# A change to a kernel

A Trainium2 kernel in raw Bass. Each change is traced through the code before it is run; then its result is given, and at the end why.

## The inputs

From the reference program:

~~~python
D_MODEL = 1024
BATCH = 1
SEQ = 256
DEPTH = 1
DEC_BATCH = 8
DEC_SEQ = 1
PAST_LEN = 2048
PAGE_SIZE = 128
POOL_WIDTH = D_MODEL // 2
POOL_GROUPS = 4
POOL_GROUP_DIM = POOL_WIDTH // POOL_GROUPS
POOL_WINDOWS = (2, 4, 8, 16)
POOL_HIST = max(POOL_WINDOWS) - 1
MLSTM_WIDTH = D_MODEL - POOL_WIDTH
MLSTM_HEADS = 4
HEAD_DIM = MLSTM_WIDTH // MLSTM_HEADS
CHUNK = 128
MIX_WIDTH = POOL_WIDTH + MLSTM_WIDTH
IN_COLS = POOL_WIDTH + 4 * MLSTM_WIDTH + 2 * MLSTM_HEADS
N_EXPERTS = 32
TOP_K = 4
D_FF = D_MODEL
SWIGLU_ALPHA = 1.702
SWIGLU_LIMIT = 7.0
MOE_BLOCK = 128
PLE_DIM = 256
DN_ALPHA = (2 * DEPTH) ** 0.25
DN_BETA = (8 * DEPTH) ** -0.25
LN_EPS = 1e-5
F32 = jnp.float32
kernel_name = 'hybrid_pool_mlstm_moe_deepnorm_step'
_drawn_inputs = setup_inputs
def setup_inputs(seed: int = 0) -> dict:
    key = jax.random.key(seed)
    ks = jax.random.split(key, 27)
    def nrm(k, shape, s):
        return s * jax.random.normal(k, shape, F32)
    H, dh = MLSTM_HEADS, HEAD_DIM
    return {
        'x_prompt': nrm(ks[0], (BATCH, SEQ, D_MODEL), 1.0),
        'x_sample': nrm(ks[1], (DEC_BATCH, DEC_SEQ, D_MODEL), 1.0),
        'state_pool': nrm(ks[2], (DEPTH, DEC_BATCH, POOL_HIST, POOL_WIDTH), 1.0),
        'state_mlstm_C': nrm(ks[3], (DEPTH, DEC_BATCH, H, dh, dh), 0.1),
        'state_mlstm_n': nrm(ks[4], (DEPTH, DEC_BATCH, H, dh), 0.1),
        'state_mlstm_m': nrm(ks[5], (DEPTH, DEC_BATCH, H), 0.5),
        'p_prompt': nrm(ks[6], (DEPTH, BATCH, SEQ, PLE_DIM), 1.0),
        'p_sample': nrm(ks[7], (DEPTH, DEC_BATCH, DEC_SEQ, PLE_DIM), 1.0),
        'w_in': nrm(ks[8], (DEPTH, D_MODEL, IN_COLS), D_MODEL ** -0.5),
        'b_i': nrm(ks[9], (DEPTH, H), 0.1),
        'b_f': jax.random.uniform(ks[10], (DEPTH, H), F32, 3.0, 6.0),
        'w_pool': nrm(ks[11], (DEPTH, POOL_GROUPS, POOL_GROUP_DIM, POOL_GROUP_DIM), POOL_GROUP_DIM ** -0.5),
        'pool_scale': 1.0 + nrm(ks[12], (DEPTH, POOL_WIDTH), 0.1),
        'mh_g': 1.0 + nrm(ks[13], (DEPTH, MLSTM_WIDTH), 0.1),
        'w_out': nrm(ks[14], (DEPTH, MIX_WIDTH, D_MODEL), DN_BETA * MIX_WIDTH ** -0.5),
        'ln1_g': 1.0 + nrm(ks[15], (DEPTH, D_MODEL), 0.1),
        'ln1_b': nrm(ks[16], (DEPTH, D_MODEL), 0.02),
        'w_router': nrm(ks[17], (DEPTH, D_MODEL, N_EXPERTS), D_MODEL ** -0.5),
        'b_router': nrm(ks[18], (DEPTH, N_EXPERTS), 0.01),
        'w_mlp1': nrm(ks[19], (DEPTH, N_EXPERTS, D_MODEL, 2 * D_FF), D_MODEL ** -0.5),
        'b_mlp1': nrm(ks[20], (DEPTH, N_EXPERTS, 2 * D_FF), 0.02),
        'w_mlp2': nrm(ks[21], (DEPTH, N_EXPERTS, D_FF, D_MODEL), DN_BETA * D_FF ** -0.5),
        'b_mlp2': nrm(ks[22], (DEPTH, N_EXPERTS, D_MODEL), 0.02),
        'ln2_g': 1.0 + nrm(ks[23], (DEPTH, D_MODEL), 0.1),
        'ln2_b': nrm(ks[24], (DEPTH, D_MODEL), 0.02),
        'w_ple': nrm(ks[25], (DEPTH, PLE_DIM, D_MODEL), DN_BETA * PLE_DIM ** -0.5),
        'w_ple_gate': nrm(ks[26], (DEPTH, D_MODEL, D_MODEL), D_MODEL ** -0.5),
    }
def setup_inputs(seed=0):
    import zlib
    import numpy as np
    out = dict(_drawn_inputs(seed))
    spreads = {}
    factors = {'b_router': 3.347, 'b_mlp1': 8.0, 'b_mlp2': 6.29, 'ln2_b': 2.974}
    for name, (base, spread) in spreads.items():
        noise = np.random.default_rng([zlib.crc32(name.encode()), seed]).standard_normal(out[name].shape)
        drawn = base * np.exp(spread * noise) if base else spread * noise
        out[name] = __import__('jax').numpy.asarray(drawn.astype(out[name].dtype))
    for name, factor in factors.items():
        out[name] = (out[name] * factor).astype(out[name].dtype)
    return out
~~~

## The kernel

This version passes the check below. Parts that the changes do not touch are left out, as marked.

~~~python
from contextlib import ExitStack
import numpy as np
import concourse.bass as bass
from concourse import mybir
F32 = mybir.dt.float32
BF16 = mybir.dt.bfloat16
I32 = mybir.dt.int32
U32 = mybir.dt.uint32
ALU = mybir.AluOpType
ACT = mybir.ActivationFunctionType
AX = mybir.AxisListType
P = 128
D = 1024
KD = D // P
SEQ = 256
SAMPLES = 8
TOK = SEQ + SAMPLES
CHUNKS = [(0, P), (P, P), (SEQ, SAMPLES)]
# ... lines 19 to 24 left out
EXPERTS = 32
# ... lines 26 to 28 left out
BLOCK = 64
PASSES = -(-TOK // BLOCK)
STEP = 4
TABLE = PASSES * EXPERTS + 2 * STEP
GTABLE = TABLE + 1
FAR = 16384.0
ALPHA = 2.0 ** 0.25
# ... lines 36 to 47 left out
C_ID, C_CAUSAL, C_BEFORE, C_ONES, C_SLOT = 0, 128, 256, 384, 512
# ... lines 49 to 58 left out
C_END = C_PLACE + TABLE
# ... lines 60 to 81 left out
def build(nc, consts, x_prompt, x_sample, state_pool, state_C, state_n, state_m, p_prompt, p_sample,
# ... lines 83 to 86 left out
    with ExitStack() as ctx:
        def sb(name, shape, dt=F32):
            return ctx.enter_context(nc.sbuf_tensor(name, shape, dt))
        sems = {}
        def sem(name):
            if name not in sems:
                sems[name] = ctx.enter_context(nc.semaphore(name))
            return sems[name]
        ctx.enter_context(nc.allow_non_contiguous_dma(reason="gate columns and small states"))
        ring = sb("ring", [P, SLOTS, SLOT])
        cst = sb("cst", [P, C_END])
# ... lines 98 to 109 left out
        ln1_row = pool_side[:, 0:D]
# ... lines 111 to 119 left out
        bank = [ctx.enter_context(nc.psum_tensor(f"bank{b}", [P, 512], F32)) for b in range(8)]
# ... lines 121 to 129 left out
        ident = cst[:, C_ID:C_ID + P]
        ones = cst[:, C_ONES:C_ONES + P]
        eps = cst[:, C_EPS:C_EPS + 1]
        xtok = xreg[:, 0:3 * D].rearrange("p (c d) -> p c d", c=3)
# ... lines 134 to 164 left out
        before16 = sb("before16", [P, P], BF16)[:, :]
        ones16 = sb("ones16", [P, P], BF16)[:, :]
        mask = sb("mask", [P, 3, EXPERTS], BF16)[:, :, :]
# ... lines 168 to 172 left out
        s_bn = stat[0:STATES, 16:22]
        s_mv = stat[0:STATES, 22:24]
        h_bn = sb("h_bn", [P, HEADS, 6])
# ... lines 176 to 182 stand in the diff
        ln1_cols = small[:, 142:158].rearrange("p (s k) -> p s k", s=2)
        ln1_shift = [stat[:, 58 + c:59 + c] for c in range(3)]
        sdiag = scol[0:STATES, 3, :]
        scq = sb("scq", [P, STATES])[:, :]
        ln1_rows_of_pairs = sb("ln1_rows_of_pairs", [P, 2, KD])[:, :, :]
        s_spread = small[0:2 * HEADS, 54:86]
        ukeep = sb("ukeep", [P, 4, HIST + SAMPLES])
        SMALL_OUTS = 8
# ... lines 191 to 215 left out
        pos_table = part(3 * TABLE).rearrange("p (c n) -> p c n", c=3)
        gate_table = part(3 * GTABLE).rearrange("p (c n) -> p c n", c=3)
        assert off[0] <= T_O * TOK
        onehot = part(3 * BLOCK).rearrange("p (c s) -> p c s", c=3)
        places = part(3 * 2 * EXPERTS).rearrange("p (c r e) -> p c r e", c=3, r=2)
        xgT = part(512).rearrange("p (q h s) -> p q h s", q=4, h=2)
# ... lines 222 to 229 left out
        early_wple = moe[:, glu_at + 512:glu_at + 512 + 2 * D].rearrange("p (k n) -> p k n", k=2)
        assert glu_at + 512 + 2 * D <= TILES * TOK
        early_p = hist_mix[:, 512:1024].rearrange("p (i k) -> p i k", i=2)
        early_pT = moe[:, glu_at:glu_at + 2 * (P + SAMPLES)].rearrange("p (k n) -> p k n", k=2)
        mix_flat = mixT[:, :, :].rearrange("p k n -> p (k n)")
        eout = mix_flat[:, 0:512]
        hotT = mix_flat[:, 512:512 + 2 * TOK].rearrange("p (b t) -> p b t", b=2)
        combine_in = mix_flat[:, 0:512 + 2 * TOK]
        embedded_rows = mix_flat[:, 1088:1088 + D]
        embedded_samples = hist_mix[:, 768:1024]
# ... lines 240 to 247 left out
        place_parts = sb("place_parts", [2 * EXPERTS, TOK], BF16)[:, :]
        far_row = place_parts[0:1, 0:3 * EXPERTS]
# ... lines 250 to 252 left out
        x1T = xT
# ... lines 254 to 277 left out
        def gate_out(c):
            return ring[:, 10 + c, 0:D]
# ... lines 280 to 285 stand in the diff
                      1: (bank[5][:, :], bank[0][:, 0:256], bank[2][:, 0:256])}
        PIECES = {0: (slice(0, 512), slice(512, 1024)), 1: (slice(0, 512), slice(512, 768), slice(768, 1024))}
# ... lines 288 to 292 left out
        before = [2 if s < 4 else 1 if s < 10 else 0 for s in range(SLOTS)]
        @block.sync
        def _(sp):
            for c in (0, 1, 2):
                t0, n = CHUNKS[c]
                src = x_prompt[0, t0:t0 + n, :] if c < 2 else x_sample[:, 0, :]
                sp.dma_start(xtok[0:n, c, :], src).then_inc(sem(f"x_in{c}"), 16)
# ... lines 300 to 311 left out
            sp.dma_start(cst[:, C_ID + P:C_END], consts[:, C_ID + P:C_END]).then_inc(sem("cst_in"), 16)
# ... lines 313 to 371 left out
            for c in range(2):
                sp.dma_start(xtok[:, c, :], x_prompt[0, c * P:(c + 1) * P, :]).then_inc(sem("x_again"), 16)
            sp.wait_ge(sem("rest_cleared"), 1)
            sp.dma_start(xtok[0:SAMPLES, 2, :], x_sample[:, 0, :]).then_inc(sem("x_again"), 16)
# ... lines 376 to 389 left out
            sp.dma_start(early_wple, w_ple[0].rearrange("(k p) n -> p k n", p=P)).then_inc(sem("ple_in"), 16)
            sp.wait_ge(sem("mix_ps"), 3)
# ... lines 392 to 394 left out
            sp.wait_ge(sem("mix_ps"), 5)
# ... lines 396 to 419 left out
            npass = sp.value_load(extra[0:1, 0:1], min_val=0, max_val=PASSES - 1) + 1
# ... lines 421 to 432 left out
            sp.dma_start(ring[:, 4, :].rearrange("p (k n) -> p k n", k=2),
                         w_ple[0].rearrange("(k p) n -> p k n", p=P)).then_inc(sem("ple_in"), 16)
# ... lines 435 to 455 left out
            sp.wait_ge(sem("small_out"), 16 * SMALL_OUTS)
        @block.tensor
        def _(pe):
# ... lines 459 to 553 left out
            def sample_rows(i):
# ... lines 555 to 559 left out
                pe.transpose(bank[6][0:STATES, i * HD:(i + 1) * HD], scol[:, i, :], ident).then_inc(sem("srow_ps"), 1)
# ... lines 561 to 616 left out
              .then_inc(sem("wsum_ps"), 1)
            project(19)
            pe.wait_ge(sem("terms_done"), 1)
# ... lines 620 to 625 stand in the diff
                    for k in ks:
                        w = ring[:, k // 2, :].rearrange("p (k n) -> p k n", k=2)
                        last = pe.matmul(banks[half][0:n, :], mixT[:, k, t0:t0 + n],
                                         w[:, k % 2, half * 512:half * 512 + 512], start=(k == 0), stop=(k == KD - 1))
                    if ks[-1] == KD - 1:
                        last.then_inc(sem("mix_ps"), 1)
            def turn_rows(c, half, ready):
                n = CHUNKS[c][1]
                pe.wait_ge(sem("rows_summed"), ready)
                b, at = TURNED[c][half]
                for k in range(4 if c < 2 else KD):
                    kk = 4 * half + k
                    width = n if c == 2 else P
                    last = pe.transpose(b[:, at + k * width:at + k * width + n],
                                        xtok[0:n, c, kk * P:(kk + 1) * P], ident[0:n, 0:n])
                last.then_inc(sem("x1T_ps"), 1)
            def router(c, done):
                t0, n = CHUNKS[c]
                pe.wait_ge(sem("x1T_done"), done)
                for k in range(KD):
                    q = k % 4
                    last = pe.matmul(logits_bank[c][32 * q:32 * q + EXPERTS, 0:n], wrout[:, k, :], x1T[:, k, t0:t0 + n],
                                     start=(k < 4), stop=(k >= 4))
                last.then_inc(sem("part_ps"), 1)
# ... lines 650 to 658 left out
            first, second = (bank[0], bank[1]), (bank[2], bank[5])
# ... lines 660 to 664 left out
            pe.transpose(bank[7][0:STATES, 0:P], scq, ident).then_inc(sem("scq_ps"), 1)
# ... lines 666 to 673 left out
            pe.transpose(bank[3][0:HEADS, 0:P], CT[:, :, HD], ident).then_inc(sem("cfin_ps"), 1)
# ... lines 675 to 691 left out
            last.then_inc(sem("mix_ps"), 1)
            pe.wait_ge(sem("pT_done"), 1)
            turn_rows(0, 0, 1)
            turn_rows(0, 1, 2)
            mix(1, second, range(4, KD), (0,))
            pe.wait_ge(sem("wsum_ready"), 2)
            router(0, 2)
            turn_rows(2, 0, 3)
# ... lines 700 to 745 stand in the diff
                        last = pe.matmul(bank[2][BLOCK * h:BLOCK * (h + 1), :], where, rows_, start=(c == 0), stop=(c == 2))
                last.then_inc(sem("gathered"), 1)
            def turn_places():
                pe.wait_ge(sem("passes_ready"), 1)
                for c, (t0, n) in enumerate(CHUNKS):
                    last = pe.transpose(bank[3][0:2 * EXPERTS, t0:t0 + n],
                                        places[0:n, c].rearrange("p r e -> p (r e)"), ident[0:n, 0:n])
                last.then_inc(sem("pos_ps"), 1)
# ... lines 754 to 779 left out
                    missing = 1 if closing and s == slot_of(0) else 0
                    pe.wait_ge(sem(f"slot{s}"), i4 * 12 + 16 * (before[s] + landings(u) - missing))
# ... lines 782 to 788 stand in the diff
                        col = FF * t + 512 * q
                        pe.matmul(bank[q][BLOCK * t:BLOCK * (t + 1), :], sel[:, j % 2, 0:BLOCK],
                                  bias_parts[:, col:col + 512], start=True, stop=False)
                def product(k, rows_, q):
                    for t in range(2):
                        col = FF * t + 512 * q
                        last = pe.matmul(bank[q][BLOCK * t:BLOCK * (t + 1), :], xgT[:, k % 4, k // 4, :],
                                         rows_[:, col:col + 512], start=False, stop=(k == KD - 1))
                    return last
                for k in range(KD):
# ... lines 799 to 804 stand in the diff
                    else:
                        landed(u, i4, closing)
                    if k == 5:
                        pe.wait_ge(sem("comb_read"), n * 3 + 3)
                    if k < KD - 2:
# ... lines 810 to 824 left out
                    elif k == 5:
                        combine(2, (j + 1) % 2)
# ... lines 827 to 833 stand in the diff
                if final_one:
                    for _ in range(2):
                        pe.matmul(bank[2][:, 0:384], ident, xtok[:, 0, 0:384], start=True, stop=True)
# ... lines 837 to 849 left out
                for k in range(8):
# ... lines 851 to 856 left out
                    for h in range(2):
                        last = pe.matmul(bank[4][BLOCK * h:BLOCK * (h + 1), :], aT[:, m, BLOCK * t:BLOCK * (t + 1)],
                                         w[:, k % 2, 512 * h:512 * h + 512], start=False, stop=(k == 7))
# ... lines 860 to 875 stand in the diff
            with pe.Fori(0, npass * EXPERTS - STEP, STEP) as n:
                for j in range(STEP):
                    expert(n + j, j)
            for j in range(STEP):
# ... lines 880 to 886 stand in the diff
            pe.wait_ge(sem("out_done"), npass * EXPERTS + 1)
            done = npass * (3 * EXPERTS)
            pe.wait_ge(sem("comb_read"), done + 1)
            pe.wait_ge(sem("hotT_done"), npass * EXPERTS)
            combine(0, (STEP - 1) % 2, LAST_BANKS[0])
            combine(2, (STEP - 1) % 2, LAST_BANKS[2])
            pe.wait_ge(sem("xg_copied"), npass * EXPERTS)
# ... lines 894 to 898 left out
            def embedding():
                for half in range(2):
# ... lines 901 to 903 left out
                    last.then_inc(sem("ple_ps"), 1)
            def turn_x2(c, before):
                n = CHUNKS[c][1]
                for half in range(2):
# ... lines 908 to 910 left out
                    for k in range(4):
                        kk = 4 * half + k
# ... lines 913 to 925 left out
            pe.wait_ge(sem("ple_in"), 32)
# ... lines 927 to 935 left out
            pe.wait_ge(sem("ple_done"), 5)
# ... lines 937 to 947 left out
        def _(dve):
            counts = {}
            def step(ins, name="dve_chain"):
                counts[name] = counts.get(name, 0) + 1
                ins.then_inc(sem(name), 1)
                dve.wait_ge(sem(name), counts[name])
            TT = dve.tensor_tensor
            TS = dve.tensor_scalar
            STT = dve.scalar_tensor_tensor
# ... lines 957 to 971 left out
            def more(ins, name="dve_chain"):
                counts[name] = counts.get(name, 0) + 1
                ins.then_inc(sem(name), 1)
# ... lines 975 to 1087 left out
            dve.engine_nop().then_inc(sem("vtok_done"), 1)
# ... lines 1089 to 1097 left out
            dve.wait_ge(sem("dve_chain"), counts["dve_chain"])
            dve.engine_nop().then_inc(sem("num_done"), 1)
# ... lines 1100 to 1103 left out
            def head(c, num, dsum):
# ... lines 1105 to 1111 left out
                dve.wait_ge(sem("dve_chain"), counts["dve_chain"])
                for h in range(HEADS):
                    more(dve.bn_aggr(h_mv[:, h, :], h_bn[:, h, :]), "h_mv_ready")
                dve.wait_ge(sem("h_mv_ready"), counts["h_mv_ready"])
# ... lines 1116 to 1131 left out
            dve.memset(xtok[:, 2, 0:D // 2], 0.0).then_inc(sem("rest_cleared"), 1)
# ... lines 1133 to 1138 left out
            dve.wait_ge(sem("dve_chain"), counts["dve_chain"])
# ... lines 1140 to 1143 left out
            dve.wait_ge(sem("dve_chain"), counts["dve_chain"])
            dve.engine_nop().then_inc(sem("num_done"), 1)
# ... lines 1146 to 1150 left out
            dve.wait_ge(sem("dve_chain"), counts["dve_chain"])
# ... lines 1152 to 1166 left out
            for h in range(HEADS):
                ins = STT(mixT[:, 4 + h, SEQ:TOK],
                          bank[7][:, P:P + STATES].rearrange("p (b h) -> p h b", h=HEADS)[:, h, :], mhg[:, h:h + 1],
                          proj[:, T_O + h, SEQ:TOK], ALU.mult, ALU.mult)
# ... lines 1171 to 1181 stand in the diff
                step(dve.reciprocal(row_rstd[c][0:n, :], row_rstd[c][0:n, :]))
                step(TS(ln1_shift[c][0:n, :], row_mv[c][0:n, 0:1], row_rstd[c][0:n, :], -1.0, ALU.mult, ALU.mult),
                     "ln1_scale")
                more(STT(row_term[0:n, c, :], row_terms[0:n, 0:EXPERTS], ln1_shift[c][0:n, :],
                         row_terms[0:n, EXPERTS:2 * EXPERTS], ALU.mult, ALU.add))
            def residual(c, half, b):
# ... lines 1188 to 1193 stand in the diff
                dve.wait_ge(sem("dve_chain"), counts["dve_chain"])
                dve.wait_ge(sem("logits_ps"), i + 1)
                step(STT(logits[0:n, c, :], logits_bank[c][0:n, P:P + EXPERTS], row_rstd[c][0:n, :], row_term[0:n, c, :],
                         ALU.mult, ALU.add))
# ... lines 1198 to 1205 left out
            def peak_of(i):
                c = ORDER[i]
                n = CHUNKS[c][1]
                more(TS(peak[0:n, c:c + 1], top[0:n, c, 0:1], -1.0, None, ALU.mult), "top_ready")
            def gates_of(i):
                c = ORDER[i]
                n = CHUNKS[c][1]
                dve.wait_ge(sem("top_exp"), i + 1)
# ... lines 1214 to 1218 left out
            for half in range(2):
                dve.wait_ge(sem("mix_ps"), half + 1)
# ... lines 1221 to 1226 left out
            step(STT(x, x, ALPHA, mix2, ALU.mult, ALU.add), "rows_summed")
            for half in range(2):
                half_stats(2, half, x[:, 512 * half:512 * half + 512])
            moments(2, "row_mv")
            dve.wait_ge(sem("mix_ps"), 4)
            residual(1, 0, bank[2])
# ... lines 1233 to 1274 stand in the diff
                        s = slice(512 * h, 512 * h + 512)
                        ins = STT(total[:, c, s], ins_bank[h][:, :], gate_table[:, c, bass.ds(n, 1)], total[:, c, s],
                                  ALU.mult, ALU.add)
                else:
                    for h in range(2):
                        s = slice(P * h, P * h + P)
# ... lines 1281 to 1283 left out
            def expert(n, j, final_one=False):
# ... lines 1285 to 1287 left out
                dve.wait_ge(sem("gathered"), n + 1)
# ... lines 1289 to 1295 left out
                for q in range(2):
# ... lines 1297 to 1301 left out
                    TS(glu[:, q, :], hb[:, 0, :], LIMIT, None, ALU.min).then_inc(sem("halves_ready"), 1)
                    TS(lin[:, q, :], hb[:, 1, :], LIMIT, -LIMIT, ALU.min, ALU.max).then_inc(sem("halves_ready"), 1)
                    dve.wait_ge(sem("halves_ready"), n * 4 + 2 * q + 2)
                    STT(lin[:, q, :], lin[:, q, :], 1.0, glu[:, q, :], ALU.add, ALU.mult).then_inc(sem("h_read"), 1)
# ... lines 1306 to 1309 left out
                if not final_one:
                    hot_turned(n + 1, (j + 1) % 2)
                    turned(n + 1)
                dve.wait_ge(sem("comb_read"), n * 3 + 4)
# ... lines 1314 to 1344 stand in the diff
            for i in range(3):
                gates_of(i)
            begin_sum(total[:, 1, :], 1, "total_ready")
            dve.wait_ge(sem("passes_ready"), 1)
            npass = dve.value_load(extra[0:1, 0:1], min_val=0, max_val=PASSES - 1) + 1
# ... lines 1350 to 1356 left out
            def last_sum(c):
# ... lines 1358 to 1362 left out
                dve.engine_nop().then_inc(sem("comb_read"), 1)
# ... lines 1364 to 1380 left out
            def output(c, s, sig, embedded, rows=None):
# ... lines 1382 to 1384 left out
                dve.wait_ge(sem("ple_done"), embedded)
# ... lines 1386 to 1411 left out
        def _(act):
            act.dma_start(ident, consts[:, C_ID:C_ID + P]).then_inc(sem("x_in0"), 16)
# ... lines 1414 to 1430 left out
            act.copy(gate_parts, bank[6][:, 0:TOK]).then_inc(sem("gates_done"), 1)
            act.wait_ge(sem("gates_ps"), 2)
            act.wait_ge(sem("gate_in"), 48)
            act.activation(gates[:, :], bank[6][0:2 * HEADS, 0:TOK], ACT.Identity, bias=gbias).then_inc(sem("gates_done"), 1)
# ... lines 1435 to 1449 left out
            def bias_part(part_):
                r = slice(0, (3 - part_) * EXPERTS)
                act.copy(bias_parts[r, :], bsrc[r, :]).then_inc(sem("bias_cast"), 1)
# ... lines 1453 to 1466 left out
            for src, dst in ((s_gate[:, 0:1], S_DW), (s_col[S_INTER], S_SC)):
                act.activation(s_col[dst], src, ACT.Exp, bias=s_col[S_NM]).then_inc(sem("s_exp_done"), 1)
# ... lines 1469 to 1473 left out
            act.copy(ktok[:, 1], bank[5][:, :].rearrange("p (h d) -> p h d", h=HEADS)).then_inc(sem("ktok_done"), 1)
# ... lines 1475 to 1480 left out
            def root(out_, in_, name):
                act.activation(out_, in_, ACT.Sqrt, bias=eps[0:in_.shape[0], :]).then_inc(sem(name), 1)
# ... lines 1483 to 1489 left out
            act.copy(vtok[:, 1, :, 0:HD], bank[3][:, :].rearrange("p (h d) -> p h d", h=HEADS)).then_inc(sem("vtok_done"), 1)
# ... lines 1491 to 1496 left out
            act.copy(row_terms, bank[7][:, 0:2 * EXPERTS]).then_inc(sem("terms_done"), 1)
            empty_tile(19)
            act.wait_ge(sem("cfin_ps"), 1)
            act.copy(urow[:, :], bank[7][0:HIST + SAMPLES, :]).then_inc(sem("cfin_done"), 1)
# ... lines 1501 to 1506 left out
            act.copy(ncol_out[:, :], bank[3][0:HEADS, 0:P]).then_inc(sem("cfin_done"), 1)
            act.copy(Cfin, bank[4][:, :].rearrange("p (h d) -> p h d", h=HEADS)).then_inc(sem("cfin_done"), 1)
            def ln1_root(i, c):
                n = CHUNKS[c][1]
                act.wait_ge(sem("row_mv"), i + 1)
                root(row_rstd[c][0:n, :], row_mv[c][0:n, 1:2], "row_rstd")
            def ln1_rows(i, c, turned):
                n = CHUNKS[c][1]
                act.wait_ge(sem("ln1_scale"), i + 1)
                act.wait_ge(sem("x1T_ps"), turned)
                for half in range(2):
                    x = xtok[0:n, c, 512 * half:512 * half + 512]
                    act.activation(x, x, ACT.Identity, bias=ln1_shift[c][0:n, :], scale=row_rstd[c][0:n, :])\
                       .then_inc(sem("ln1_ready"), 1)
            def turned_rows(c, half, count):
                t0, n = CHUNKS[c]
                b, at = TURNED[c][half]
                ks, width = (4, P) if c < 2 else (KD, n)
                act.wait_ge(sem("x1T_ps"), count)
# ... lines 1526 to 1531 stand in the diff
                act.copy(LOGIT_PARTS[c], logits_bank[c][:, 0:CHUNKS[c][1]]).then_inc(sem("part_done"), 1)
            def top_exp(i):
                c = ORDER[i]
                n = CHUNKS[c][1]
                act.wait_ge(sem("top_ready"), i + 1)
                act.activation(weight[0:n, c, :], logits[0:n, c, :], ACT.Exp, bias=peak[0:n, c:c + 1])\
                   .then_inc(sem("top_exp"), 1)
            act.wait_ge(sem("pT_ps"), 1)
            act.wait_ge(sem("shT_done"), 1)
            act.copy(early_pT, bank[6][:, :].rearrange("p (k n) -> p k n", k=2)[:, :, 0:P + SAMPLES]).then_inc(sem("pT_done"), 1)
            ln1_root(0, 0)
            act.wait_ge(sem("mix_ps"), 3)
# ... lines 1544 to 1546 left out
            turned_rows(0, 0, 1)
            turned_rows(0, 1, 2)
            ln1_rows(0, 0, 2)
            parts_out(0)
            ln1_root(1, 2)
            turned_rows(2, 0, 3)
# ... lines 1553 to 1562 stand in the diff
            for half in range(2):
                act.dma_start(eout[BLOCK * half:BLOCK * half + 1, :], ln1_b[0:1, 512 * half:512 * half + 512])\
                   .then_inc(sem("ln1_in"), 16)
            def embedded_early(half):
                act.wait_ge(sem("ple_ps"), half + 2)
                act.copy(embedded_rows[:, 512 * half:512 * half + 512], EMBED_BANKS[1][half][:, :]).then_inc(sem("ple_done"), 1)
            embedded_early(0)
            for i in range(3):
                top_exp(i)
            def expert(n, j, final_one=False):
                for q in range(2):
                    act.wait_ge(sem("halves_ready"), n * 4 + 2 * q + 1)
                    act.activation(sig[:, q, :], glu[:, q, :], ACT.Sigmoid, scale=SIG).then_inc(sem("sig_ready"), 1)
                if not final_one:
                    act.wait_ge(sem("gathered"), n + 2)
                    act.copy(hist_mix[:, 0:512], bank[2][:, :]).then_inc(sem("xg_copied"), 1)
                act.wait_ge(sem("aT_ps"), n + 1)
                act.copy(aT, bank[3][:, :].rearrange("p (m s) -> p m s", m=4)).then_inc(sem("aT_done"), 1)
                act.wait_ge(sem("units_used"), n * UNITS + UNITS)
                act.copy(eout, bank[4][:, :]).then_inc(sem("out_done"), 1)
            act.wait_ge(sem("gathered"), 1)
            act.copy(hist_mix[:, 0:512], bank[2][:, :]).then_inc(sem("xg_copied"), 1)
            warm = stat[:, 57:58]
            act.activation(warm, eps, ACT.Sigmoid)
            embedded_early(1)
            act.wait_ge(sem("ple_done"), 3)
            act.nop().then_inc(sem("out_done"), 1)
            act.wait_ge(sem("gates_table"), 2)
            for q in range(1, 4):
                act.copy(gate_table[32 * q:32 * q + SAMPLES, 2, :], gate_table[0:SAMPLES, 2, :])\
# ... lines 1593 to 1598 left out
            act.wait_ge(sem("ple_ps"), 3)
            act.copy(part_high, xtok[0:SAMPLES, 2, :]).then_inc(sem("part_cast"), 1)
# ... lines 1601 to 1604 left out
            act.copy(part_mid, xtok[0:SAMPLES, 2, :]).then_inc(sem("part_cast"), 1)
            act.wait_ge(sem("part_cast"), 2)
            act.copy(sample_parts[32:32 + SAMPLES, :], part_mid).then_inc(sem("sample_moved"), 1)
            act.wait_ge(sem("part_rest"), 2)
            act.copy(sample_parts[0:SAMPLES, :], part_high).then_inc(sem("sample_moved"), 1)
            act.wait_ge(sem("sample_moved"), 11)
            act.wait_ge(sem("passes_ready"), 1)
            npass = act.value_load(extra[0:1, 0:1], min_val=0, max_val=PASSES - 1) + 1
# ... lines 1613 to 1619 left out
            act.copy(pT, P_BANK.rearrange("p (k t) -> p k t", k=2)).then_inc(sem("pT_done"), 1)
            act.activation(warm, eps, ACT.Sqrt)
            def last_root(i, c):
                n = CHUNKS[c][1]
                act.wait_ge(sem("row_mv"), i + 4)
# ... lines 1625 to 1633 left out
            def embedded():
                for half in range(2):
                    act.wait_ge(sem("ple_ps"), 4 + half)
                    act.copy(ring[:, 0, 512 * half:512 * half + 512], EMBED_BANKS[0][half][:, :]).then_inc(sem("ple_done"), 1)
# ... lines 1638 to 1646 left out
            act.wait_ge(sem("comb_read"), npass * (3 * EXPERTS) + 3)
# ... lines 1648 to 1656 left out
            for q in range(4):
                act.copy(ring[0:SAMPLES, 2, 256 * q:256 * q + 256], embedded_samples[32 * q:32 * q + SAMPLES, :])\
                   .then_inc(sem("ple_done"), 1)
# ... lines 1660 to 1666 left out
        def _(pool):
            chain = [0]
            def step(ins):
                chain[0] += 1
                ins.then_inc(sem("pool_chain"), 1)
                pool.wait_ge(sem("pool_chain"), chain[0])
# ... lines 1673 to 1676 left out
            for g, w in enumerate(WINDOWS):
# ... lines 1678 to 1686 left out
                first = window[:, src, 16:32]
# ... lines 1688 to 1698 left out
                pool.engine_nop().then_inc(sem("z_ready"), 1)
# ... lines 1700 to 1707 left out
            pool.engine_nop().then_inc(sem("scq_parts"), 1)
# ... lines 1709 to 1714 left out
            pool.engine_nop().then_inc(sem("wr_ready"), 1)
# ... lines 1716 to 1721 left out
            pool.engine_nop().then_inc(sem("Cnew_done"), 1)
            pool.wait_ge(sem("cfin_done"), 3)
            pool.dma_start(pool_sample[0, :, HIST - 1, :], urow[HIST:HIST + SAMPLES, :]).then_inc(sem("small_out"), 16)
            pool.dma_start(C_prompt[0, 0].rearrange("h v k -> v h k"), Cfin).then_inc(sem("small_out"), 16)
            pool.dma_start(n_prompt[0, 0], ncol_out[:, :]).then_inc(sem("small_out"), 16)
            pool.dma_start(m_prompt[0].rearrange("b h -> h b"), m2).then_inc(sem("small_out"), 16)
            pool.wait_ge(sem("srow_ready"), 3)
            pool.dma_start(n_sample[0].rearrange("b h k -> (b h) k"), srow[:, SN, :]).then_inc(sem("small_out"), 16)
            pool.dma_start(m_sample.rearrange("o b h -> (b h) o"), s_col[S_M]).then_inc(sem("small_out"), 16)
            pool.dma_start(pool_sample[0, :, 0:HIST - 1, :], state_pool[0, :, 1:HIST, :]).then_inc(sem("small_out"), 16)
            pool.dma_start(pool_prompt[0, 0], urow[0:HIST, :]).then_inc(sem("small_out"), 16)
# ... lines 1733 to 1738 stand in the diff
                pool.wait_ge(sem("gate4_ready"), i + 1)
                step(pool.tensor_scalar(table, weight[0:n, c, :].unsqueeze(1).to_broadcast([n, PASSES, EXPERTS]),
                                        gate_sum[0:n, c, 1:2], None, ALU.mult))
            pool.engine_nop().then_inc(sem("gates_table"), 1)
            rows_ = xtok[0:SAMPLES, 2, :]
            pool.wait_ge(sem("sample_begun"), 1)
            pool.wait_ge(sem("gathered"), 1)
            pool.wait_ge(sem("part_cast"), 1)
            pool.tensor_tensor(rows_, rows_, part_high, ALU.subtract).then_inc(sem("part_rest"), 1)
            pool.wait_ge(sem("part_cast"), 2)
            pool.tensor_tensor(sample_parts[64:64 + SAMPLES, :], rows_, part_mid, ALU.subtract).then_inc(sem("part_rest"), 1)
# ... lines 1750 to 1770 left out
~~~

## The check

Each version is built for the chip and then run in the instruction-level simulator with its race detector on. The run must end, and the outputs must be finite and agree with the reference within bounds. A version can fail by a data race, a semaphore race, a deadlock, NaN or inf, wrong values, a read of memory that it has not written, or a refusal by the build. The simulator fills memory that was never written with NaN and refuses most reads of bytes that still belong to an earlier tile. The race detector takes semaphore waits and drains, with what follows from them, as order. Queue order serves between TensorE's matmuls and transposes, except in the row-tile case below; on another engine it does not order a compute instruction's write after an earlier compute instruction's read, whatever the distance. It also counts as data races, when nothing orders them, two engines on one PSUM bank and 32-partition quadrant, reads included; two matmuls from different row tiles of one tiling mode into one bank and quadrant; and two Pool instructions in which different Q7 cores both read or both write the same 16 partitions, the cores being counted from each operand's start partition. A wait on an engine's compute instruction covers its earlier compute instructions. Most reads of SBUF or PSUM bytes last written under another tensor's name are refused, padding included.

## Change 1, to the kernel above

~~~diff
--- before.py
+++ after.py
@@ -176,7 +176,7 @@
         h_mv = stat[:, 30:38].rearrange("p (h m) -> p h m", h=HEADS)
         h_rstd = stat[:, 38:42]
         ln_bn = stat[:, 42:54]
-        row_bn = [ln_bn, h_bn[:, 0:2, :].rearrange("p h s -> p (h s)"), h_bn[:, 2:4, :].rearrange("p h s -> p (h s)")]
+        row_bn = [ln_bn, h_bn[:, 0:4, :].rearrange("p h s -> p (h s)"), sb("ln_bn2", [P, 12])]
         row_mv = [stat[:, 30 + 2 * c:32 + 2 * c] for c in range(3)]
         row_rstd = [stat[:, 38 + c:39 + c] for c in range(3)]
         ln2_cols = small[:, 126:142].rearrange("p (s k) -> p s k", s=2)
@@ -280,6 +280,8 @@
         def final(c, n):
             return total[0:n, c, :] if c < 2 else xtok[0:n, 2, :]
         LAST_BANKS = {0: (bank[7], bank[4]), 1: (bank[2], bank[3]), 2: (bank[5], bank[0])}
+        QUARTERS = (bank[7], bank[6])
+        EARLY_PLACES = bank[4][:, 256:256 + 2 * EXPERTS]
         P_BANK = bank[1][:, 0:2 * P]
         EMBED_BANKS = {0: (bank[1], bank[6]), 1: (bank[4], bank[7]), 2: (bank[5],)}
         GATE_BANKS = {0: (bank[5][:, :], bank[0][:, :]), 2: (bank[1][:, 0:256],),
@@ -620,6 +622,14 @@
             for g in range(4):
                 last = pe.transpose(bank[7][0:HIST + SAMPLES, g * P:(g + 1) * P], ukeep[:, g, :], ident)
             last.then_inc(sem("cfin_ps"), 1)
+            def turn_quarter(quarter):
+                pe.wait_ge(sem("rows_summed"), 5 + quarter)
+                if quarter:
+                    pe.wait_ge(sem("x1T_done"), 4)
+                for k in range(2):
+                    kk = 4 + 2 * quarter + k
+                    last = pe.transpose(QUARTERS[quarter][:, k * P:k * P + P], xtok[:, 1, kk * P:(kk + 1) * P], ident)
+                last.then_inc(sem("x1T_ps"), 1)
             def mix(c, banks, ks, halves=(0, 1)):
                 t0, n = CHUNKS[c]
                 for half in halves:
@@ -700,46 +710,63 @@
             logit_rows(0)
             router(2, 3)
             mix(1, second, range(4, 6), (1,))
+            turn_rows(1, 0, 4)
             logit_rows(1)
             mix(1, second, range(6, KD), (1,))
-            turn_rows(1, 0, 4)
-            turn_rows(1, 1, 5)
+            turn_quarter(0)
+            turn_quarter(1)
+            router(1, 6)
             def early_embedding(half, ks):
                 for k in ks:
                     last = pe.matmul(EMBED_BANKS[1][half][:, :], early_pT[:, k, 0:P],
                                      early_wple[:, k, 512 * half:512 * half + 512], start=(k == 0), stop=(k == 1))
                 if ks[-1] == 1:
                     last.then_inc(sem("ple_ps"), 1)
-            pe.wait_ge(sem("ple_in"), 16)
-            for k in range(2):
-                for q in range(4):
-                    last = pe.matmul(EMBED_BANKS[2][0][32 * q:32 * q + SAMPLES, 0:256], early_pT[:, k, P:P + SAMPLES],
-                                     early_wple[:, k, 256 * q:256 * q + 256], start=(k == 0), stop=(k == 1))
-            last.then_inc(sem("ple_ps"), 1)
-            router(1, 5)
+            def early_samples():
+                for k in range(2):
+                    for q in range(4):
+                        last = pe.matmul(EMBED_BANKS[2][0][32 * q:32 * q + SAMPLES, 0:256], early_pT[:, k, P:P + SAMPLES],
+                                         early_wple[:, k, 256 * q:256 * q + 256], start=(k == 0), stop=(k == 1))
+                last.then_inc(sem("ple_ps"), 1)
             def count_places(a, later):
                 m = CHUNKS[a][1]
-                pe.matmul(bank[3][:, a * EXPERTS:(a + 1) * EXPERTS], before16[0:m, :], mask[0:m, a, :],
-                          start=False, stop=False)
+                if a == 1:
+                    pe.matmul(bank[3][:, EXPERTS:2 * EXPERTS], before16[0:m, :], mask[0:m, 1, :], start=False, stop=False)
                 for c in later:
                     pe.matmul(bank[3][:, c * EXPERTS:(c + 1) * EXPERTS], ones16[0:m, :], mask[0:m, a, :],
                               start=False, stop=False)
                 return pe.matmul(bank[3][:, 3 * EXPERTS:4 * EXPERTS], ones16[0:m, :], mask[0:m, a, :],
                                  start=False, stop=(a == 1))
+            def gather_chunk(c):
+                m = CHUNKS[c][1]
+                for h in range(2):
+                    last = pe.matmul(bank[2][BLOCK * h:BLOCK * (h + 1), :], onehot[0:m, c, 0:BLOCK],
+                                     xtok[0:m, c, 512 * h:512 * h + 512], start=(c == 0), stop=(c == 1))
+                return last
             pe.wait_ge(sem("mask_ready"), 2)
             pe.wait_ge(sem("mix2_done"), 4)
+            pe.matmul(EARLY_PLACES, ones16[0:1, :], far_row[:, 0:2 * EXPERTS], start=True, stop=False)
+            pe.matmul(EARLY_PLACES[:, 0:EXPERTS], before16, mask[:, 0, :], start=False, stop=False)
+            pe.matmul(EARLY_PLACES[:, EXPERTS:2 * EXPERTS], ones16, mask[:, 0, :], start=False, stop=False)
+            pe.matmul(EARLY_PLACES[:, EXPERTS:2 * EXPERTS], before16[0:SAMPLES, :], mask[0:SAMPLES, 2, :],
+                      start=False, stop=True).then_inc(sem("pos_ps"), 1)
             pe.matmul(bank[3][:, 0:3 * EXPERTS], ones16[0:1, :], far_row, start=True, stop=False)
-            count_places(0, (2, 1))
+            count_places(0, (1,))
             count_places(2, (1,))
             logit_rows(2)
-            early_embedding(0, (0, 1))
+            pe.wait_ge(sem("ple_in"), 16)
+            early_samples()
+            pe.wait_ge(sem("ln1_ready"), 4)
+            pe.wait_ge(sem("onehot_ready"), 1)
+            gather_chunk(0)
+            gather_chunk(2)
             pe.wait_ge(sem("mask_ready"), 3)
             count_places(1, ()).then_inc(sem("pos_ps"), 1)
-            early_embedding(1, (0,))
+            early_embedding(0, (0,))
             def gather(n):
                 for c, (_, m) in enumerate(CHUNKS):
                     for h in range(2):
-                        if c < 2 or n is None:
+                        if c < 2:
                             where, rows_ = onehot[0:m, c, 0:BLOCK], xtok[0:m, c, 512 * h:512 * h + 512]
                         else:
                             where, rows_ = onehot16, sample_parts[:, 512 * h:512 * h + 512]
@@ -782,7 +809,6 @@
             def expert(n, j, closing=False):
                 i4 = n - j
                 final_one = closing and j == STEP - 1
-                pe.wait_ge(sem("xgT_done"), n + 1)
                 pe.wait_ge(sem("h_read"), n * 2 + 1)
                 for t in range(2):
                     for q in range(2):
@@ -799,6 +825,7 @@
                     u = UNITS * j + k
                     s = slot_of(u)
                     rows_ = ring[:, s, :]
+                    pe.wait_ge(sem("xgT_done"), n * KD + k + 1)
                     if closing and j == 0 and k < len(late):
                         pe.wait_ge(sem("late_in"), 16 * len(late))
                         rows_ = late[k]
@@ -827,7 +854,7 @@
                 if not final_one:
                     if j == 0:
                         pe.wait_ge(sem("sample_moved"), 11)
-                    pe.wait_ge(sem("onehot_ready"), n * 3 + 5)
+                    pe.wait_ge(sem("onehot_ready"), n * 3 + 6)
                     gather(n + 1)
                     pe.wait_ge(sem("hotT_done"), n + 1)
                     spread_places((j + 1) % 2)
@@ -860,16 +887,17 @@
                     if k % 2 == 1:
                         last.then_inc(sem("units_used"), 1)
             pe.wait_ge(sem("ln1_ready"), 6)
-            pe.wait_ge(sem("onehot_ready"), 1)
-            gather(None)
+            pe.wait_ge(sem("onehot_ready"), 2)
+            gather_chunk(1).then_inc(sem("gathered"), 1)
+            early_embedding(0, (1,))
             turn_places()
             pe.wait_ge(sem("xg_copied"), 1)
             turn_gathered()
+            early_embedding(1, (0, 1))
             pe.wait_ge(sem("places_split"), 1)
             pe.wait_ge(sem("ple_done"), 1)
-            pe.wait_ge(sem("onehot_ready"), 2)
+            pe.wait_ge(sem("onehot_ready"), 3)
             spread_places(0)
-            early_embedding(1, (1,))
             pe.wait_ge(sem("ln1_in"), 48)
             pe.wait_ge(sem("passes_ready"), 1)
             npass = pe.value_load(extra[0:1, 0:1], min_val=0, max_val=PASSES - 1) + 1
@@ -880,7 +908,7 @@
                 expert(npass * EXPERTS - STEP + j, j, True)
             pe.wait_ge(sem("p_in"), 48)
             pe.wait_ge(sem("h_read"), npass * (2 * EXPERTS) + 1)
-            pe.wait_ge(sem("xgT_done"), npass * EXPERTS)
+            pe.wait_ge(sem("xgT_done"), npass * (EXPERTS * KD))
             for k in range(2):
                 last = pe.transpose(P_BANK[:, k * P:(k + 1) * P], ring[:, 5, k * P:(k + 1) * P], ident)
             last.then_inc(sem("pT_ps"), 1)
@@ -1171,11 +1199,17 @@
             ins.then_inc(sem("shT_done"), 1)
             def half_stats(c, half, x):
                 n = CHUNKS[c][1]
-                more(dve.bn_stats(row_bn[c][0:n, 6 * half:6 * half + 6], x))
+                if c != 1:
+                    more(dve.bn_stats(row_bn[c][0:n, 6 * half:6 * half + 6], x))
+                else:
+                    for i in range(x.shape[-1] // 256):
+                        piece = 2 * half + i
+                        more(dve.bn_stats(row_bn[1][:, 6 * piece:6 * piece + 6], x[:, 256 * i:256 * i + 256]))
             def moments(c, name):
                 n = CHUNKS[c][1]
+                width = 24 if c == 1 else 12
                 dve.wait_ge(sem("dve_chain"), counts["dve_chain"])
-                more(dve.bn_aggr(row_mv[c][0:n, :], row_bn[c][0:n, :]), name)
+                more(dve.bn_aggr(row_mv[c][0:n, :], row_bn[c][0:n, 0:width]), name)
             def ln1_scale(i, c):
                 n = CHUNKS[c][1]
                 dve.wait_ge(sem("row_rstd"), i + 1)
@@ -1188,6 +1222,9 @@
                 x = xtok[:, c, 512 * half:512 * half + 512]
                 step(STT(x, x, ALPHA, b[:, :], ALU.mult, ALU.add), "rows_summed")
                 half_stats(c, half, x)
+            def residual_quarter(quarter):
+                x = xtok[:, 1, 512 + 256 * quarter:768 + 256 * quarter]
+                step(STT(x, x, ALPHA, bank[5][:, 256 * quarter:256 * quarter + 256], ALU.mult, ALU.add), "rows_summed")
             def route(i):
                 c = ORDER[i]
                 n = CHUNKS[c][1]
@@ -1233,42 +1270,55 @@
             route(0)
             ln1_scale(1, 2)
             route(1)
-            peak_of(0)
-            peak_of(1)
             dve.wait_ge(sem("mix_ps"), 5)
-            residual(1, 1, bank[5])
+            for quarter in range(2):
+                residual_quarter(quarter)
+            for quarter in range(2):
+                more(dve.bn_stats(row_bn[1][:, 12 + 6 * quarter:18 + 6 * quarter],
+                                  xtok[:, 1, 512 + 256 * quarter:768 + 256 * quarter]))
             moments(1, "row_mv")
-            step(dve.memset(combine_in, 0.0))
-            for half in range(2):
-                more(dve.memset(hotT[BLOCK * half:BLOCK * half + 1, 1, :], 1.0))
-            dve.engine_nop().then_inc(sem("sum_cleared"), 1)
+            first = pos_table[:, :, 0:EXPERTS]
+            def place_rows(c):
+                counted = bank[3][:, EXPERTS:2 * EXPERTS] if c == 1 else EARLY_PLACES[:, EXPERTS * c // 2:EXPERTS * c // 2 + EXPERTS]
+                more(STT(first[:, c], mask[:, c], -FAR, counted, ALU.mult, ALU.add))
+            def first_hot(c):
+                return TT(onehot[:, c], cst[:, C_SLOT:C_SLOT + BLOCK], pos_table[:, c, 0:1].to_broadcast([P, BLOCK]),
+                          ALU.is_equal)
+            dve.wait_ge(sem("pos_ps"), 1)
+            place_rows(0)
+            place_rows(2)
             ln1_scale(2, 1)
+            dve.wait_ge(sem("dve_chain"), counts["dve_chain"])
+            more(first_hot(0))
+            more(first_hot(2), "onehot_ready")
             route(2)
-            dve.wait_ge(sem("pos_ps"), 1)
-            first = pos_table[:, :, 0:EXPERTS]
-            step(STT(first, mask, -FAR, bank[3][:, 0:3 * EXPERTS].rearrange("p (c e) -> p c e", c=3), ALU.mult, ALU.add))
-            def one_hot(n, parity, chunks=2):
-                TT(onehot[:, 0:chunks], cst[:, C_SLOT:C_SLOT + BLOCK].unsqueeze(1).to_broadcast([P, chunks, BLOCK]),
-                   pos_table[:, 0:chunks, bass.ds(n, 1)].to_broadcast([P, chunks, BLOCK]), ALU.is_equal)\
-                  .then_inc(sem("onehot_ready"), 1)
-                if chunks == 2:
+            dve.wait_ge(sem("pos_ps"), 2)
+            place_rows(1)
+            dve.wait_ge(sem("dve_chain"), counts["dve_chain"])
+            first_hot(1).then_inc(sem("onehot_ready"), 1)
+            def one_hot(n, parity):
+                if n is not None:
+                    TT(onehot[:, 0:2], cst[:, C_SLOT:C_SLOT + BLOCK].unsqueeze(1).to_broadcast([P, 2, BLOCK]),
+                       pos_table[:, 0:2, bass.ds(n, 1)].to_broadcast([P, 2, BLOCK]), ALU.is_equal)\
+                      .then_inc(sem("onehot_ready"), 1)
                     TT(onehot16, cst[0:3 * 32, C_SLOT:C_SLOT + BLOCK],
                        pos_table[0:3 * 32, 2, bass.ds(n, 1)].to_broadcast([3 * 32, BLOCK]), ALU.is_equal)\
                       .then_inc(sem("onehot_ready"), 1)
+                else:
+                    n = 0
                 dve.tensor_copy(sel[:, parity, :], cst[0:3 * EXPERTS, bass.ds(n + C_SEL, 1)]
                                 .to_broadcast([3 * EXPERTS, P])).then_inc(sem("onehot_ready"), 1)
             def hot_turned(n, parity):
                 dve.wait_ge(sem("hotT_ps"), n + 1)
                 TS(hotT[:, parity, :], bank[5][:, 0:TOK], cst[:, bass.ds(n + C_PLACE, 1)], None, ALU.is_equal)\
                   .then_inc(sem("hotT_done"), 1)
-            def ln1_over(i):
-                return ln1_rows_of_pairs[:, i, :].rearrange("p (h q) -> p q h", h=2).unsqueeze(3).to_broadcast([P, 4, 2, BLOCK])
             def turned(n):
                 dve.wait_ge(sem("xgT_ps"), n + 1)
-                TT(xgT, bank[6][:, :].rearrange("p (q h s) -> p q h s", q=4, h=2), ln1_over(0), ALU.mult)\
-                  .then_inc(sem("xgT_scaled"), 1)
-                dve.wait_ge(sem("xgT_scaled"), n + 1)
-                TT(xgT, xgT, ln1_over(1), ALU.add).then_inc(sem("xgT_done"), 1)
+                for k in range(KD):
+                    q, h = k % 4, k // 4
+                    TS(xgT[:, q, h, :], bank[6][:, :].rearrange("p (q h s) -> p q h s", q=4, h=2)[:, q, h, :],
+                       ln1_rows_of_pairs[:, 0, 4 * h + q:4 * h + q + 1], ln1_rows_of_pairs[:, 1, 4 * h + q:4 * h + q + 1],
+                       ALU.mult, ALU.add).then_inc(sem("xgT_done"), 1)
             def accumulate(c, n, ins_bank):
                 if c < 2:
                     for h in range(2):
@@ -1314,31 +1364,32 @@
             dve.wait_ge(sem("dve_chain"), counts["dve_chain"])
             dve.engine_nop().then_inc(sem("h_read"), 1)
             dve.engine_nop().then_inc(sem("comb_read"), 1)
-            one_hot(0, 0, 3)
             more(dve.tensor_copy(places, first.unsqueeze(2).to_broadcast([P, 3, 2, EXPERTS])))
-            peak_of(2)
             step(dve.tensor_reduce(gsum[:, 0:1], bank[3][:, 3 * EXPERTS:4 * EXPERTS], AX.X, ALU.max))
             step(TS(idx4, cst[:, C_LIM:C_LIM + 4], gsum[:, 0:1], None, ALU.is_lt))
             step(dve.tensor_reduce(gsum[:, 1:2], idx4, AX.X, ALU.add))
             dve.wait_ge(sem("dve_chain"), counts["dve_chain"])
             step(dve.tensor_copy(extra[:, :], gsum[:, 1:2]), "passes_ready")
+            one_hot(None, 0)
+            def begin_sum(dst, c, name):
+                n = CHUNKS[c][1]
+                step(STT(dst, xtok[0:n, c, :], ALPHA, ln1_row[0:n, :], ALU.mult, ALU.mult), name)
+            dve.wait_ge(sem("pos_ps"), 3)
+            step(dve.tensor_copy(place_parts, bank[3][0:2 * EXPERTS, 0:TOK]))
+            lower = slice(EXPERTS, 2 * EXPERTS)
+            step(TT(place_parts[lower, :], bank[3][lower, 0:TOK], place_parts[lower, :], ALU.subtract), "places_split")
+            dve.wait_ge(sem("small_out"), 16 * SMALL_OUTS)
+            turned(0)
+            for i in range(3):
+                peak_of(i)
             more(dve.memset(sample_sum, 0.0))
             for c in range(3):
                 more(TT(pos_table[:, c, EXPERTS:PASSES * EXPERTS].rearrange("p (b e) -> p b e", b=PASSES - 1),
                         first[:, c, :].unsqueeze(1).to_broadcast([P, PASSES - 1, EXPERTS]),
                         cst[:, C_BLK + 1:C_BLK + PASSES].unsqueeze(2).to_broadcast([P, PASSES - 1, EXPERTS]), ALU.add))
-            def begin_sum(dst, c, name):
-                n = CHUNKS[c][1]
-                step(STT(dst, xtok[0:n, c, :], ALPHA, ln1_row[0:n, :], ALU.mult, ALU.mult), name)
+            hot_turned(0, 0)
             dve.wait_ge(sem("ln1_in"), 16)
             begin_sum(total[:, 0, :], 0, "total_ready")
-            dve.wait_ge(sem("pos_ps"), 2)
-            step(dve.tensor_copy(place_parts, bank[3][0:2 * EXPERTS, 0:TOK]))
-            lower = slice(EXPERTS, 2 * EXPERTS)
-            step(TT(place_parts[lower, :], bank[3][lower, 0:TOK], place_parts[lower, :], ALU.subtract), "places_split")
-            dve.wait_ge(sem("small_out"), 16 * SMALL_OUTS)
-            turned(0)
-            hot_turned(0, 0)
             dve.wait_ge(sem("ple_ps"), 3)
             dve.wait_ge(sem("dve_chain"), counts["dve_chain"])
             begin_sum(sample_row, 2, "sample_begun")
@@ -1526,6 +1577,11 @@
                 act.copy(x1T[:, 4 * half:4 * half + ks, t0:t0 + n],
                          b[:, at:at + ks * width].rearrange("p (k t) -> p k t", k=ks)[:, :, 0:n])\
                    .then_inc(sem("x1T_done"), 1)
+            def turned_quarter(quarter):
+                act.wait_ge(sem("x1T_ps"), 5 + quarter)
+                act.copy(x1T[:, 4 + 2 * quarter:6 + 2 * quarter, P:2 * P],
+                         QUARTERS[quarter][:, 0:2 * P].rearrange("p (k t) -> p k t", k=2))\
+                   .then_inc(sem("x1T_done"), 1)
             def parts_out(i):
                 c = ORDER[i]
                 act.wait_ge(sem("part_ps"), i + 1)
@@ -1553,10 +1609,11 @@
             parts_out(1)
             ln1_rows(1, 2, 3)
             turned_rows(1, 0, 4)
-            turned_rows(1, 1, 5)
+            turned_quarter(0)
+            turned_quarter(1)
             ln1_root(2, 1)
             parts_out(2)
-            ln1_rows(2, 1, 5)
+            ln1_rows(2, 1, 6)
             act.wait_ge(sem("ple_ps"), 1)
             act.copy(embedded_samples, EMBED_BANKS[2][0][:, 0:256]).then_inc(sem("ple_done"), 1)
             act.wait_ge(sem("sum_cleared"), 1)
@@ -1733,6 +1790,11 @@
             step(pool.memset(gate_table, 0.0))
             step(pool.memset(gate_table[:, :, 0:1], ALPHA))
             pool.engine_nop().then_inc(sem("gates_table"), 1)
+            pool.wait_ge(sem("mix_ps"), 3)
+            step(pool.memset(combine_in, 0.0))
+            for half in range(2):
+                step(pool.memset(hotT[BLOCK * half:BLOCK * half + 1, 1, :], 1.0))
+            pool.engine_nop().then_inc(sem("sum_cleared"), 1)
             for i, c in enumerate(ORDER):
                 n = CHUNKS[c][1]
                 table = gate_table[0:n, c, 1:1 + PASSES * EXPERTS].rearrange("p (b e) -> p b e", b=PASSES)
~~~

### Trace

1. The diff, hunk by hunk.
   - `row_bn`: chunk 1 takes 24 columns of `h_bn`, chunk 2 takes a new `ln_bn2` of 12.
   - Names: `QUARTERS` is banks 7 and 6, `EARLY_PLACES` is bank 4 columns 256 to 319.
   - PE: `turn_quarter` (`rows_summed` 5, 6; `x1T_done` 4; `x1T_ps`).
   - PE: `turn_rows(1, 0, 4)` moves up, `router(1, 6)`, `early_samples` (bank 5), early counts (bank 4, `pos_ps` 1), `gather_chunk` (bank 2).
   - PE `expert`: `xgT_done` is counted per k; `onehot_ready` becomes `n * 3 + 6`.
   - PE prologue: `gather_chunk(1)`, both early embeddings (banks 4, 7), `onehot_ready` 2 and 3.
   - PE tail: `xgT_done` at `npass * (EXPERTS * KD)`.
   - DVE: `half_stats`, `moments`, `residual_quarter`; `place_rows`, `first_hot`, `one_hot(None, 0)`; `turned` as eight TS. All `peak_of` calls, `turned(0)` and `hot_turned(0, 0)` change place.
   - ACT: `turned_quarter`, `ln1_rows(2, 1, 6)`.
   - Pool: clears `combine_in` and sets the `hotT` rows to 1.0, then increments `sum_cleared`.

2. Statistics. `h_bn` is [P, 4 heads, 6], so `h_bn[:, 0:4, :]` is 24 columns. `half_stats(1, 0, x)` writes pieces 0 and 1 (columns 0 to 11), and the quarters write 12 to 17 and 18 to 23. `moments(1)` waits `dve_chain` and reads 24. The three buffers are disjoint. The new tensor is 48 bytes per partition. Closed.

3. Transposes of chunk 1. `rows_summed` reaches 1 and 2 for chunk 0, 3 for chunk 2, 4 for `residual(1, 0, bank[2])`, then 5 and 6 for the quarters. `x1T_done` reaches 4 after `turned_rows(1, 0, 4)`, then 5 and 6, so `router(1, 6)` has all eight k. Can the earlier `turn_rows(1, 0, 4)` block `logit_rows(1)` in a circle? `rows_summed` 4 needs `mix_ps` 4, from a matmul issued before it, and DVE issues `residual(1, 0, ...)` before `route(0)`. No circle. Bank 6 is copied by `early_pT` before `pT_done`, which PE waits for. The earlier readers of bank 7 lie partly in lines left out.

4. Banks 4, 5 and 2. `early_embedding(0, (0,))` overwrites bank 4 with start. Do the `EARLY_PLACES` reads precede it? `place_rows(0)` and `place_rows(2)` are issued before `route(2)`, and PE waits `mask_ready` 3 first; a wait on that instruction covers the earlier ones. `early_samples` writes bank 5 after `turn_quarter(1)` waited `rows_summed` 6, so both reads of bank 5 are over. `gather_chunk(0)` starts bank 2 after `onehot_ready` 1, which follows `residual(1, 0, bank[2])`. Each half h has its own two quadrants, so start on h = 1 leaves the bits of h = 0 alone, as the Trainium skill's PSUM page gives the zero region.

5. One-hot counts. `first_hot(2)` makes 1, `first_hot(1)` makes 2, `one_hot(None, 0)` makes 3. Each expert adds 3: expert 0 reaches 6 = `0 * 3 + 6`, expert 5 reaches 21 = `5 * 3 + 6`. The gather of chunk 0 needs `first_hot(0)`, earlier in the queue than the increment waited for. Closed.

6. `xgT_done`. `turned(0)` gives 1 to 8; expert 0 waits k + 1, expert 1 waits 8 + k + 1. The last expert ends at `npass * 256`, the tail's value. The scale and shift are `[P, 1]` operands from the same tensor, and the PSUM side is one tensor input. Legal.

7. Pool's clear. `combine_in` covers flat columns 0 to 1039 of `mixT`, inside k = 0 to 3 (1056 columns). Has PE finished those at `mix_ps` 3? `mix(0, ...)` increments for each half, and the third is the printed `last.then_inc(sem("mix_ps"), 1)` before `pT_done`. After it, only `range(4, KD)`, `range(4, 6)` and `range(6, KD)` of chunk 1 are multiplied, so k < 4 must already be issued. TensorE matmuls complete in program order. The clear is ordered.

8. Does `hot_turned(0, 0)` on DVE follow Pool's clear of `hotT`? DVE no longer clears it. The chain would be: ACT waits `sum_cleared`, later does the `xg_copied` copy, PE waits `xg_copied` 1 before `turn_gathered()`, and DVE's `turned(0)` waits `xgT_ps` 1. As order this serves, but it makes `turned(0)` depend on everything ACT issues before that copy, which has to be followed.

9. ACT's printed order after `sum_cleared`: two DMAs into `eout`, `embedded_early(0)`, then
   `for i in range(3): top_exp(i)`,
   and only afterwards `act.wait_ge(sem("gathered"), 1)` and `act.copy(hist_mix[:, 0:512], bank[2][:, :]).then_inc(sem("xg_copied"), 1)`.
   `embedded_early(0)` waits `ple_ps` 2, given by `early_embedding(0, (1,))`, which PE issues before its `xg_copied` wait; that passes. `top_exp(0)` waits `sem("top_ready")` at 1.

10. Who increments `top_ready`? In the printed code only `peak_of`. The diff removes `peak_of(0)`, `peak_of(1)` after `route(1)` and `peak_of(2)` after `places`, and puts in their stead:
    `turned(0)`
    `for i in range(3): peak_of(i)`.
    All three now follow `turned(0)` on DVE.

11. Following the circle. DVE in `turned(0)` executes `dve.wait_ge(sem("xgT_ps"), n + 1)` with n = 0. PE's order is `gather_chunk(1)`, `early_embedding(0, (1,))`, `turn_places()`, `pe.wait_ge(sem("xg_copied"), 1)`, `turn_gathered()`. The body of `turn_gathered` is left out, but it is the step between the gathered rows' copy and `xgT_ps`. ACT cannot make the copy before `top_exp(0)` passes, and that needs DVE past `turned(0)`.
    Values at the stop: `top_ready` 0 against 1 on ACT, `xg_copied` 0 against 1 on PE, `xgT_ps` 0 against 1 on DVE.

12. Might another increment release it? Could `xg_copied` come from elsewhere? The initial copy plus `npass * 32 - 1` from the experts make `npass * EXPERTS`, exactly the value PE waits for at the end, so no spare exists. An additional `top_ready` in the hidden part of `route` would let `top_exp(i)` pass before its `peak` is written, so counts of i + 1 fit `peak_of` alone. Before the change all three peaks preceded `turned(0)`, and the circle was absent.

13. Is anything met earlier? The places checked in steps 2 to 7 close where their lines are printed, and no new operand looks illegal. Each engine's wait is in straight-line code, so the circle forms on every schedule. Forecast: ACT, PE and DVE stop on one another just before the expert loop, a deadlock caused by moving `peak_of` behind `turned(0)`.

Verdict before the run: it deadlocks (chance of passing: 3 in 100).

### Result

The version deadlocked.

~~~text
DeadlockException: Deadlock detected!
simulate(): machine quiescent with 41 timeline(s) still parked — deadlock:
  core 0 I-1394: parked on SemWait { wait: SyncWait { sync_type: semaphore, id: 205, ant_name: Some("xg_copied"), wait_mode: sem_ge_imm, wait_value: Some(1), wait_reg: None }, receive_overhead_ns: 29 }
  core 0 I-140: parked on SemWait { wait: SyncWait { sync_type: semaphore, id: 146, ant_name: Some("units_used"), wait_mode: sem_ge_imm, wait_value: Some(2), wait_reg: None }, receive_overhead_ns: 0 }
  core 0 I-3199: parked on SemWait { wait: SyncWait { sync_type: semaphore, id: 206, ant_name: Some("xgT_ps"), wait_mode: sem_ge_imm, wait_value: Some(1), wait_reg: None }, receive_overhead_ns: 7 }
[cut]
~~~

## Trying a fix

Step 11 found this circle. The message parks I-1394 on `xg_copied` at 1 and I-3199 on `xgT_ps` at 1, which are the PE and DVE waits. ACT's `top_ready` line is not visible in the cut message. I-140 on `units_used` at 2 likely only follows.

~~~diff
--- before.py
+++ after.py
@@ -1380,7 +1380,7 @@
             step(TT(place_parts[lower, :], bank[3][lower, 0:TOK], place_parts[lower, :], ALU.subtract), "places_split")
             dve.wait_ge(sem("small_out"), 16 * SMALL_OUTS)
-            turned(0)
             for i in range(3):
                 peak_of(i)
+            turned(0)
             more(dve.memset(sample_sum, 0.0))
             for c in range(3):
~~~

The three `peak_of` calls need only results of the three routes, whose `dve_chain` counts earlier steps have awaited. `top_ready` reaches 3 before DVE waits for `xgT_ps`, so ACT passes `top_exp`, copies the gathered rows and releases PE. The waits before the peaks, `pos_ps` 3 and `small_out`, need no peak. No count or buffer changes. The remaining risk is a bank or tensor overlap in left-out lines that the deadlock hid, such as the banks of the logits. Chance of passing: 80 in 100.

The patched version passed the check.

The run confirms that the circle is gone and that no second fault stood behind it in the simulator; the patched version was not run on a chip. The swap cures the fault without a new wait. It gives up only the place of `turned(0)` ahead of the three `peak_of` calls. Issuing ACT's `top_exp` after its first `xg_copied` copy would also break this circle. That the peaks need "only results of the three routes" rested partly on left-out lines of `route`.

## Why change 1 failed

The rule comes from the code: each engine passes its waits in program order, so a producer must not stand behind a wait whose release itself depends on the consumer's wait having passed. A wait that the consumer's engine releases before it reaches the consuming wait makes no circle.

In the kernel before, all three `peak_of` calls preceded `turned(0)`, which kept the same ACT order safe.

A chip would hang as well (not run); the Trainium skill's page on debugging hangs names unsatisfiable semaphore waits as a cause.

The trace in hindsight. Steps 9 to 11 decided it and hold. Recounted: `xg_copied` ends at 1 + (npass * 32 - 1), `xgT_done` ends at npass * 256, `combine_in` spans 1040 of 1056 columns, and `onehot_ready` reaches 6 and 21.

Step 11 rested on the left-out body of `turn_gathered` for `xgT_ps`; the parked `xgT_ps` wait supports it. Step 3 left the readers of bank 7 open, and step 7 inferred chunk 1's early k from left-out lines. The patched version keeps both and ran clean in the simulator. Step 8's order also stands in the patched version.

To carry over. When a producer such as `peak_of` is moved later behind another wait on its engine, check what its consumer's engine must still issue after the consuming wait, and whether the new wait ahead of the producer depends on that.
